# A change to a kernel

A Trainium2 kernel in raw Bass for eight cores. Each change is traced through the code before it is run; then its result is given, and at the end why.

## The inputs

From the reference program:

~~~python
D_MODEL = 1024
BATCH = 4
SEQ = 4096
DEPTH = 1
D_MIX = 2 * D_MODEL
D_POOL = D_MIX // 2
D_MLSTM = D_MIX - D_POOL
POOL_WINDOWS = (2, 4, 8, 16)
N_POOL_GROUPS = len(POOL_WINDOWS)
POOL_GROUP_DIM = D_POOL // N_POOL_GROUPS
N_HEADS = 4
HEAD_DIM = D_MLSTM // N_HEADS
QKV_BLOCK = 4
N_QKV_BLOCKS = D_MLSTM // QKV_BLOCK
CONV_WIDTH = 5
CHUNK = 128
N_DIRS = 2
EPS = 1e-6
NEG_INF = -1e30
def setup_inputs(seed: int = 0) -> dict:
    key = jax.random.key(seed)
    ks = jax.random.split(key, 20)
    nrm = jax.random.normal
    f32 = jnp.float32
    x = nrm(ks[0], (BATCH, SEQ, D_MODEL), f32)
    norm_in_g = 1.0 + 0.1 * nrm(ks[1], (DEPTH, D_MODEL), f32)
    w_in = nrm(ks[2], (DEPTH, D_MODEL, 2 * D_MIX), f32) * D_MODEL ** -0.5
    pool_w = nrm(ks[3], (DEPTH, N_POOL_GROUPS, POOL_GROUP_DIM, POOL_GROUP_DIM), f32) * POOL_GROUP_DIM ** -0.5
    pool_scale = 1.0 + 0.1 * nrm(ks[4], (DEPTH, D_POOL), f32)
    conv_w = nrm(ks[5], (DEPTH, CONV_WIDTH, D_MLSTM), f32) * CONV_WIDTH ** -0.5
    conv_b = 0.01 * nrm(ks[6], (DEPTH, D_MLSTM), f32)
    w_q = nrm(ks[7], (DEPTH, N_QKV_BLOCKS, QKV_BLOCK, QKV_BLOCK), f32) * QKV_BLOCK ** -0.5
    w_k = nrm(ks[8], (DEPTH, N_QKV_BLOCKS, QKV_BLOCK, QKV_BLOCK), f32) * QKV_BLOCK ** -0.5
    w_v = nrm(ks[9], (DEPTH, N_QKV_BLOCKS, QKV_BLOCK, QKV_BLOCK), f32) * QKV_BLOCK ** -0.5
    w_gates = nrm(ks[10], (DEPTH, N_DIRS, 3 * D_MLSTM, 2 * N_HEADS), f32) * (3 * D_MLSTM) ** -0.5
    b_i = 0.1 * nrm(ks[11], (DEPTH, N_DIRS, N_HEADS), f32)
    b_f = jnp.linspace(3.0, 6.0, N_HEADS, dtype=f32) + 0.1 * nrm(ks[12], (DEPTH, N_DIRS, N_HEADS), f32)
    b_gates = jnp.concatenate([b_i, b_f], axis=-1)
    mh_norm_w = 1.0 + 0.1 * nrm(ks[13], (DEPTH, D_MLSTM), f32)
    skip_w = 1.0 + 0.1 * nrm(ks[14], (DEPTH, D_MLSTM), f32)
    w_out = nrm(ks[15], (DEPTH, D_MIX, D_MODEL), f32) * D_MIX ** -0.5
    norm_out_g = 1.0 + 0.1 * nrm(ks[16], (D_MODEL,), f32)
    return {"x": x, "norm_in_g": norm_in_g, "w_in": w_in, "pool_w": pool_w, "pool_scale": pool_scale,
            "conv_w": conv_w, "conv_b": conv_b, "w_q": w_q, "w_k": w_k, "w_v": w_v,
            "w_gates": w_gates, "b_gates": b_gates, "mh_norm_w": mh_norm_w, "skip_w": skip_w,
            "w_out": w_out, "norm_out_g": norm_out_g}
~~~

## The kernel

This version passes the check below. Parts that the changes do not touch are left out, as marked.

~~~python
import numpy as np
import concourse.bass as bass
import concourse.mybir as mybir
from concourse.bass_utils import run_bass_kernel_spmd
F32 = mybir.dt.float32
BF16 = mybir.dt.bfloat16
AF = mybir.ActivationFunctionType
ALU = mybir.AluOpType
D = 1024
SEQ = 4096
NOWN = 2048
EPS = 1e-6
POOL_WINDOWS = (2, 4, 8, 16)
BAND_AT = [0, 130, 262, 398]
BAND_END_AT = [542, 671, 801, 933]
N_BAND = 1072
def merged(*lists):
    placed = []
    for n, elements in enumerate(lists):
        total = sum(w for w, _ in elements) or 1.0
        at = 0.0
        for j, (w, steps) in enumerate(elements):
            placed.append((at / total, n, j, steps))
            at += w
    placed.sort(key=lambda p: p[:3])
    return [s for p in placed for s in p[3]]
def x_list(tiles):
    out = []
    for x in tiles:
        ahead = [("xstat", x + 2)] if x + 2 < 32 else []
        more = [("xdma", x + 3)] if 5 <= x + 3 < 32 else []
        out.append((1.0, [("xn", x)] + ahead))
        out.append((1.0, [("xtr", x)] + more + ([("utst", x // 4)] if x % 4 == 3 and x >= 15 else [])))
    return out
# ... lines 35 to 53 left out
def kv_list(T):
    return [(0.5, [("ct", T), ("vt", T, 0)]), (0.5, [("vt", T, 1), ("va1", T)] + ([("vrst", T)] if T >= 16 else []))]
def scan_list(d, T, kv=()):
    upd = T != (31 if d == 0 else 16)
    out = [(0.6, [("S", 0, T), ("srst", T), ("ctst", T)])] + list(kv) if d == 0 else []
    def u(h):
        return [("U", d, T, h), ("X", d, T, h)] if upd else []
    def cb(h):
        return [("cb", d, T, h)] if upd else []
    def ev(h):
        return [("hf", T, h)] if d == 0 else [("ho", T, h)]
    out.append((0.8, [("B", d, T, 0)]))
    out.append((1.4, [("dn", d, T, 0)] + u(0)))
    out.append((1.4, ev(0) + ev(1) + cb(0) + u(1)))
    out.append((0.8, cb(1) + [("B", d, T, 1)]))
    out.append((1.4, [("dn", d, T, 1)] + u(2)))
    out.append((1.4, ev(2) + ev(3) + cb(2) + u(3)))
    out.append((0.1, cb(3) + ([("hfst", T)] if d == 0 and T < 30 else [])))
    return out
def b_list(b):
    out = [(2.0, [("gate", b), ("gb1", b)]), (3.5, [("gexp", b), ("gln", b)])]
    if b < 4:
        out += [(2.0, [("suf", b)]), (0.8, [("gc", b), ("gz", b)]), (1.0, [("gx", b)])]
        for T in range(4 * b, 4 * b + 4):
            out += kv_list(T)
        out.append((0.8, []))
        for h in range(4):
            out.append((1.0, [("UU", b, h), ("X1", b, h)] + ([("cb", 0, 15, h)] if b == 3 else [])))
        return out
    out += [(0.8, [("gc", b), ("gz", b)]), (1.0, [("gx", b)])]
    out += kv_list(4 * b)
    for T in range(4 * b, 4 * b + 4):
        out += scan_list(0, T, kv_list(T + 1) if T % 4 != 3 else ())
    return out
def px_elements(T):
    return [(1.75, [("px", T, 0)]), (1.75, [("px", T, 1)])]
def bulk_list(p):
    first, second = px_elements(2 * p + 1), px_elements(2 * p) if p >= 8 else []
    if p == 15:
        return first + second + [(1.75, [("mz", p, j)]) for j in range(4)]
    out = first + [(1.75, [("pz", p + 1, 0)]), (1.75, [("pz", p + 1, 1)])]
    out += [(0.35, [("band", p + 1, 0)]), (1.75, [("pz", p + 1, 2)]), (0.35, [("band", p + 1, 1)]), (1.75, [("pz", p + 1, 3)])]
    if p == 7:
        return out + [(0.35, [("band", 8, 2)]), (0.35, [("band", 8, 3)])]
    out += [(0.0, ([("wld", "out2")] if p == 14 else []) + [("ldu", p - 1)]), (0.35, [("band", p + 1, 2)]), second[0], (0.35, [("band", p + 1, 3)]), second[1]]
    return out + [(1.75, [("mz", p, j)]) for j in range(4)]
def fa_list(T):
    return [(2.5, [("bn", T)]), (2.0, [("rs", T)]), (0.5, [("nm", T)]), (2.5, [("hn", T)]), (0.5, [("sct", T)]),
            (1.5, [("hT", T), ("ymt", T)]), (5.0, [("ym", T)])]
def fb_list(T):
    return [(3.5, [("wo", T, 0), ("oo", T, 0)]), (4.5, [("wo", T, 1), ("oo", T, 1)]), (1.5, [("osq", T)]), (1.0, [("os", T)]),
            (1.0, [("outt", T), ("outst", T)])]
def fold_lists(b):
    if b == 0:
        return [(0.3, [("bdt", i)]) for i in range(32)] + [(0.3, [("fold", cc)]) for cc in range(8)] + [(0.3, [("foldev",)])]
    if b == 1:
        return [(1.5, [("aq", h), ("aqev", h)]) for h in range(2)] + [(0.5, [("ldpw",)])]
    if b == 2:
        return [(1.0, [("pws", g)]) for g in range(4)] + [(1.0, [("pfold", i)]) for i in range(4)]
    if b == 3:
        return [(1.0, [("pfold", i)]) for i in range(4, 16)]
    return []
WEIGHTS_AT = {1: [("wld", "pxT")], 2: [("wld", "pz")]}
def order():
    steps = [("xdma", x) for x in range(5)] + [("xstat", 0), ("xstat", 1)]
    steps += [s for _, e in x_list(range(0, 4)) for s in e]
    steps += [("wld", "mx")] + [("cd", j) for j in range(5)]
    steps += [s for _, e in x_list([4]) for s in e]
    for b in range(8):
        steps += WEIGHTS_AT.get(b, [])
        steps += merged(a_list(b), b_list(b - 1) if b > 0 else [], x_list([x for x in range(4 * b + 5, 4 * b + 9) if x < 32]),
                        fold_lists(b))
        if b == 7:
            steps += [("ldu", 14), ("wld", "out")]
    bulk = []
    for p in range(14, 6, -1):
        bulk += bulk_list(p)
    share = sum(w for w, _ in bulk) / 16
    steps += merged(b_list(7), bulk_list(15))
    steps += [("ldx", 30), ("ldx", 29)]
    for T in range(31, 15, -1):
        if T >= 17:
            steps += [("ldc", T - 1), ("ldqv", T - 1)]
        if T == 30:
            steps += [("ldx", 31)]
        if 16 <= T <= 28:
            steps += [("ldx", T)]
        if T == 30:
            steps += [("ldh", 29)]
        if 17 <= T <= 29:
            steps += [("ldh", T - 1)]
        part, w = [], 0.0
        while bulk and (w + bulk[0][0] / 2 <= share * 1.001 or T == 16):
            part.append(bulk.pop(0))
            w += part[-1][0]
        steps += merged(scan_list(1, T) + ([(6.0, [])] if T <= 17 else []), fa_list(T + 1) if T < 31 else [], fb_list(T + 2) if 16 < T < 30 else [], part)
    steps += merged(fa_list(16) + [(3.0, [])], fb_list(18) + fb_list(17)) + [s for _, e in fb_list(16) for s in e]
    return steps
def mm_drain(st):
    kind = st[0]
    return {"mx": ("act", "mx"),
            "conv": ("act", "conv"), "q": ("dve", "q"), "gate": ("dve", "gb1"), "gc": ("act", "gx"), "vt": ("dve", "vt"), "S": ("dve", "SR"), "px": ("act", "px"),
            "pz": ("act", "pz"), "mz": ("act", "mz"), "band": ("dve", "band"), "hT": ("dve", "ymt"), "wo": ("dve", "oo"),
            "aq": ("dve", "aqev"), "pfold": ("act", "pfold")}.get(kind)
class Plan:
    def __init__(self, steps):
        self.steps = steps
        self.nth, self.total = {}, {}
        self.use, self.freed = {}, {"mm": [], "pd": [], "bb": []}
        for st in steps:
            self.total[st[0]] = self.total.get(st[0], 0) + 1
            assert st not in self.nth, st
# ... lines 166 to 182 left out
    def take(self, ring, st, engine, drain):
        self.use[st] = len(self.freed[ring])
        self.freed[ring].append((engine, drain))
class Lane:
    def __init__(self, name, eng, sems, plan):
        self.name, self.eng, self.sems, self.plan = name, eng, sems, plan
        self.seen = {}
    def wait_ge(self, sem, n):
        if n > self.seen.get(sem, 0):
            self.eng.wait_ge(self.sems[sem], n)
            self.seen[sem] = n
    def after(self, engine, *step):
        self.wait_ge(engine + "_" + step[0], self.plan.nth[step])
class Sems(dict):
    def __init__(self, nc):
        super().__init__()
        self.nc = nc
    def __missing__(self, name):
        self[name] = self.nc.alloc_semaphore(name="s_" + name)
        return self[name]
class K:
    pass
def bank_free(pe, ring, depth, st):
    u = pe.plan.use[st]
    if u >= depth:
        engine, drain = pe.plan.freed[ring][u - depth]
        pe.after(engine, *drain)
def mm(lane, k, *st):
    return k.MM[lane.plan.use[st] % 4]
def build_program():
    nc = bass.Bass("TRN2", target_bir_lowering=False)
    k = K()
    def din(name, shape, dt=F32):
        return nc.dram_tensor(name, shape, dt, kind="ExternalInput").ap()
# ... lines 217 to 229 left out
    k.out = nc.dram_tensor("out", [NOWN, D], F32, kind="ExternalOutput").ap()
    def dscr(name, shape, dt):
        return nc.dram_tensor(name, shape, dt, kind="Internal").ap()
# ... lines 233 to 240 left out
    at = [16512]
    def area(size):
        o = at[0]
        at[0] += (size + 31) // 32 * 32
        return o
    def sb(name, shape, dt, offset):
        return nc.alloc_sbuf_tensor_at("sb_" + name, shape, dt, offset=offset)
    def fresh(name, shape, dt):
        n = 1
        for s in shape[1:]:
            n *= s
        return sb(name, shape, dt, area(n * (4 if dt == F32 else 2)))
# ... lines 253 to 255 left out
    k.WPX = fresh("w_px", [128, 8, D], BF16)
    k.WPZ = fresh("w_pz", [128, 8, D], BF16)
    k.CST = fresh("cst", [128, 3 * 128], F32)
    k.IDB = fresh("idb", [128, 128], BF16)
    k.G_OUT = fresh("g_out", [128, D], F32)
    k.BND = fresh("bnd", [128, N_BAND], BF16)
    k.SM = fresh("sm", [128, 80], F32)
    k.GA = fresh("ga", [128, 16, 8], F32)
    k.GF = fresh("gf", [128, 16, 8], F32)
    k.GD = fresh("gd", [128, 16, 8], F32)
    k.W1 = fresh("w1", [128, 4, 4], F32)
    k.DB = fresh("db", [128, 4], F32)
    k.ZG = fresh("zg", [128, 4, 16], F32)
    k.EX = fresh("ex", [128, 4, 8], F32)
    k.SPL = fresh("spl", [128, 4, 8], F32)
    k.SUF = fresh("suf", [128, 5, 4], F32)
    k.ZW = fresh("zw", [128, 4, 8], F32)
    k.MH = fresh("mh", [128, 4], F32)
    k.SSR = fresh("ssr", [128, 16], F32)
    k.SS = fresh("ss", [128, 8], F32)
    k.DN = fresh("dn", [128, 8], F32)
    k.BS = fresh("bs", [128, 4, 6], F32)
    k.MV = fresh("mv", [128, 4, 2], F32)
    k.RS = fresh("rs", [128, 12], F32)
    k.CS = [fresh(f"cs{h}", [128, 2, 257], F32) for h in range(4)]
    k.ST = [fresh(f"st{i}", [128, 4, 128], BF16) for i in range(2)]
    k.SR = fresh("sr", [128, 4, 128], BF16)
    k.JUNK = fresh("junk", [128, D], BF16)
    o_cb, o_hf = area(4 * 2 * 1056), area(12352)
    k.CB = [[sb(f"cb{i}_{h}", [128, 2, 257], BF16, o_cb + (i * 4 + h) * 1056) for h in range(4)] for i in range(2)]
# ... lines 286 to 305 left out
    k.HN = sb("hn", [128, D], BF16, o + 14336)
# ... lines 307 to 331 left out
    k.OO = [sb(f"oo{i}", [128, D], F32, o + i * 4096) for i in range(2)] + [sb("oo2", [128, D], F32, o_oo2)]
# ... lines 333 to 336 left out
    k.MM = [nc.alloc_psum_tensor(f"ps_mm{i}", [128, 512], F32) for i in range(4)]
    k.BB = nc.alloc_psum_tensor("ps_bb", [128, 2, 512], F32)
    k.PD = nc.alloc_psum_tensor("ps_pd", [128, 2, 512], F32)
    k.LF, k.LR, k.ONES = [k.CST[:, i * 128:(i + 1) * 128] for i in range(3)]
    k.CONVB, k.WN, k.SKIP, k.CW, k.GBIAS = k.SM[:, 0:8], k.SM[:, 8:16], k.SM[:, 16:24], k.SM[:, 24:64], k.SM[:, 64:80]
    sems = Sems(nc)
    plan = Plan(order())
    sp_program(Lane("sp", nc.sync, sems, plan), k)
    pool_program(Lane("pool", nc.gpsimd, sems, plan), k)
    act_program(Lane("act", nc.scalar, sems, plan), k)
    dve_program(Lane("dve", nc.vector, sems, plan), k)
    pe_program(Lane("pe", nc.tensor, sems, plan), k)
    for i in range(3):
        nc.sync.wait_ge(sems[f"outst{i}"], 16 * len([T for T in range(16, 32) if T % 3 == i]))
    return nc
def nth_of(T, ring):
    return len([t for t in range(16, T + 1) if t % ring == T % ring])
def sp_program(sp, k):
    s, e = sp.sems, sp.eng
    for kind, *a in sp.plan.steps:
        if kind == "xdma":
            x = a[0]
            if x >= 5:
# ... lines 360 to 397 left out
        elif kind == "ct":
            T = a[0]
# ... lines 400 to 406 left out
        elif kind == "ctst":
            T = a[0]
            sp.wait_ge(f"ct{T % 4}", 16 * (T // 4 + 1))
            e.dma_start(out=k.CT_s[T - 16, :, :], in_=k.CT[T % 4][:]).then_inc(s[f"ctst{T % 4}"], 16)
        elif kind == "srst":
            T = a[0]
            sp.after("dve", "SR", 0, T)
            e.dma_start(out=k.SR_s[T - 16, :, :].rearrange("p (h t) -> p h t", t=128), in_=k.SR[:, :, :]).then_inc(s["srst"], 16)
        elif kind == "vrst":
            T = a[0]
# ... lines 417 to 420 left out
        elif kind == "hfst":
            T = a[0]
            sp.after("act", "hf", T, 3)
            e.dma_start(out=k.HF_s[T - 16, :, :], in_=k.HF[T % 2][:]).then_inc(s[f"hfst{T % 2}"], 16)
        elif kind == "ldpw":
            sp.after("pe", "aq", 1)
            e.dma_start(out=k.PWF[:, :, :], in_=k.pool_w.rearrange("(k p) d -> p k d", p=128)).then_inc(s["c_pw"], 16)
            e.dma_start(out=k.SCL[:], in_=k.bcast[:, 2 * D:3 * D]).then_inc(s["c_pw"], 16)
            e.dma_start(out=k.G_OUT[:], in_=k.bcast[:, D:2 * D]).then_inc(s["c_gout"], 16)
        elif kind == "ldu":
            p = a[0]
# ... lines 432 to 446 left out
        elif kind == "ldc":
            T = a[0]
# ... lines 449 to 455 left out
            sp.wait_ge(f"cst{b % 2}", 16 * ((b - 4) // 2 + 1))
            e.dma_start(out=k.C3[T % 3][:, :, :], in_=k.C_s[b - 4, :, i * 1024:(i + 1) * 1024].rearrange("p (c q) -> p c q", q=128)).then_inc(s[f"ldc{T % 3}"], 16)
        elif kind == "ldqv":
            T = a[0]
# ... lines 460 to 464 left out
            sp.wait_ge(f"qst{b % 2}", 16 * ((b - 4) // 2 + 1))
            e.dma_start(out=k.Q3[T % 2][:, :, :], in_=k.Q_s[b - 4, :, i * 1024:(i + 1) * 1024].rearrange("p (c q) -> p c q", q=128)).then_inc(s[f"ldqv{T % 2}"], 16)
            sp.after("pe", "U", 0, 30, 3)
            if T <= 29:
                sp.after("pe", "U", 1, T + 2, 3)
            sp.wait_ge(f"vrst{T % 2}", 16 * nth_of(T, 2))
            e.dma_start(out=k.VA3[T % 2][:, :, :], in_=k.VAR_s[T - 16, :, :].rearrange("p (h e) -> p h e", e=257)).then_inc(s[f"ldqv{T % 2}"], 16)
            sp.after("pe", "vt", 31, 1)
            sp.after("dve", "xn", 31)
            sp.wait_ge(f"ctst{T % 4}", 16 * (T // 4 - 3))
            e.dma_start(out=k.CT3[T % 2][:], in_=k.CT_s[T - 16, :, :]).then_inc(s[f"ldqv{T % 2}"], 16)
            sp.wait_ge("srst", 16 * (T - 15))
            e.dma_start(out=k.ST[T % 2][:, :, :], in_=k.SR_s[T - 16, :, :].rearrange("p (h t) -> p h t", t=128)).then_inc(s[f"ldqv{T % 2}"], 16)
        elif kind == "ldh":
            T = a[0]
# ... lines 480 to 487 left out
            sp.wait_ge(f"hfst{T % 2}", 16 * nth_of(T, 2))
            e.dma_start(out=k.HF3[(31 - T) % 3][:], in_=k.HF_s[T - 16, :, :]).then_inc(s[f"ldh{(31 - T) % 3}"], 16)
        elif kind == "ldx":
            T = a[0]
# ... lines 492 to 495 left out
                sp.wait_ge("ctst0", 64)
                sp.wait_ge("ctst1", 64)
            elif T == 29:
                sp.after("pe", "vt", 31, 1)
                sp.after("pe", "gate", 7)
                sp.after("pe", "conv", 7, 7)
            else:
                sp.wait_ge(f"outst{T % 3}", 16 * ldx_nth(T + 3))
            e.dma_start(out=k.OO[T % 3][:], in_=k.xl[T * 128:(T + 1) * 128, :]).then_inc(s[f"ldx{T % 3}"], 16)
        elif kind == "outst":
            T = a[0]
            sp.after("dve", "outt", T)
            e.dma_start(out=k.out[(T - 16) * 128:(T - 15) * 128, :], in_=k.OO[T % 3][:]).then_inc(s[f"outst{T % 3}"], 16)
def ct_free(lane, T):
    if T < 20:
        lane.after("pe", "UU", T // 4 - 1 if T < 16 else 3, 3)
    else:
        lane.after("pe", "U", 0, T - 4, 3)
        lane.wait_ge(f"ctst{T % 4}", 16 * ((T - 4) // 4 - 3))
def c_of(lane, k, T):
    if T == 31:
        lane.after("act", "conv", 7, 7)
        return k.CTB[1][:, 3, :, :]
    lane.wait_ge(f"ldc{T % 3}", 16 * (ldx_nth(T) - (1 if T % 3 == 1 else 0)))
    return k.C3[T % 3]
def qv_of(lane, k, T):
    if T == 31:
        lane.after("dve", "q", 7, 7)
        lane.after("dve", "vt", 31, 1)
        lane.after("pool", "va1", 31)
        lane.after("dve", "SR", 0, 31)
        lane.wait_ge("ct3", 128)
        return k.QTB[1][:, 3, :, :], k.VAR[1], k.CT[3], k.SR
    lane.wait_ge(f"ldqv{T % 2}", 64 * ((31 - T) // 2 + (1 - T % 2)))
    return k.Q3[T % 2], k.VA3[T % 2], k.CT3[T % 2], k.ST[T % 2]
def ldx_nth(T):
    return len([t for t in range(T, 32) if t % 3 == T % 3])
def xt_of(x):
    return x if x in (3, 4) else x % 3
def xt_nth(x):
    return len([t for t in range(x + 1) if xt_of(t) == xt_of(x)])
def transposed(x):
    return f"tr{x % 2}", 16 * sum(2 if t >= 4 and t % 4 == 0 else 1 for t in range(x % 2, x + 1, 2))
def wait_u(lane, x):
    lane.wait_ge(*transposed(x))
    if x >= 1:
        lane.wait_ge(*transposed(x - 1))
def pool_program(pool, k):
    s, e = pool.sems, pool.eng
    w_in_v = k.w_in.rearrange("(kc p) c -> p kc c", p=128)
    e.dma_start(out=k.IDB[:], in_=k.ident[:, :], max_dma_last_dim=4096).then_inc(s["c_idb"], 16)
    load_w_mx(pool, k, w_in_v, 0)
    e.memset(k.MH[:], -0.5).then_inc(s["pool_mh"], 1)
    e.memset(k.SUF[:, 3, :], 0.0).then_inc(s["pool_suf3"], 1)
    pool.wait_ge("pool_mh", 1)
    for kind, *a in pool.plan.steps:
        if kind == "xstat":
            x = a[0]
            c = (x % 4) * 4
            pool.after("act", "xstat", x)
            if x >= 4:
                pool.after("dve", "xn", x - 4)
            e.tensor_scalar(out=k.SSR[:, c + 1:c + 2], in0=k.SSR[:, c:c + 1], scalar1=1.0 / D, scalar2=EPS,
                            op0=ALU.mult, op1=ALU.add).then_inc(s["pool_xms"], 1)
            pool.wait_ge("pool_xms", x + 1)
            e.tensor_tensor(out=k.SSR[:, c + 2:c + 3], in0=k.SSR[:, c + 1:c + 2], in1=k.MH[:, 0:1],
                            op=ALU.pow).then_inc(s["pool_xstat"], 1)
        elif kind == "cd":
            j = a[0]
            pool.wait_ge("c_idb", 16)
            pool.wait_ge("c_sm", 16)
            e.tensor_tensor(out=k.CD[:, j * 8:(j + 1) * 8, :], in0=k.IDB[:, :].unsqueeze(1).broadcast_to([128, 8, 128]),
                            in1=k.CW[:, j * 8:(j + 1) * 8].unsqueeze(2).broadcast_to([128, 8, 128]), op=ALU.mult).then_inc(s["pool_cd"], 1)
        elif kind == "edge":
            if a[0] == 0:
# ... lines 571 to 584 left out
        elif kind == "suf":
# ... lines 586 to 589 left out
            e.tensor_copy(out=k.SUF[:, 2, :], in_=k.SPL[:, 3, 0:4])
            e.tensor_tensor(out=k.SUF[:, 1, :], in0=k.SPL[:, 2, 0:4], in1=k.SPL[:, 3, 0:4], op=ALU.add).then_inc(s["pool_sufs"], 1)
            pool.wait_ge("pool_sufs", n + 1)
            e.tensor_tensor(out=k.SUF[:, 0, :], in0=k.SPL[:, 1, 0:4], in1=k.SUF[:, 1, :], op=ALU.add).then_inc(s["pool_sufs"], 1)
            pool.wait_ge("pool_sufs", n + 2)
            e.tensor_tensor(out=k.SUF[:, 4, :], in0=k.SPL[:, 0, 0:4], in1=k.SUF[:, 0, :], op=ALU.add).then_inc(s["pool_suf"], 1)
        elif kind == "va1":
            T = a[0]
# ... lines 598 to 609 left out
        elif kind == "wld":
# ... lines 611 to 624 left out
            else:
# ... lines 626 to 631 left out
                else:
                    pool.wait_ge("utst1", 80)
                    pool.after("pe", "pz", 15, 3)
                    pool.after("pe", "mz", 15, 3)
                    parts = ((4, 9),)
                for k0, k1 in parts:
                    e.dma_start(out=k.WO[:, k0:k1, :], in_=w_out_v[:, k0:k1, :], max_dma_last_dim=4096).then_inc(s["c_wo"], 16)
        elif kind == "rs":
            T = a[0]
            pool.after("dve", "bn", T)
            if T < 31:
                pool.after("act", "hn", T + 1)
            n = 31 - T
            e.tensor_scalar_add(out=k.RS[:, 0:4], in0=k.MV[:, :, 1], scalar1=EPS).then_inc(s["pool_rs1"], 1)
            pool.wait_ge("pool_rs1", n + 1)
            e.tensor_tensor(out=k.RS[:, 4:8], in0=k.RS[:, 0:4], in1=k.MH[:, 0:4], op=ALU.pow).then_inc(s["pool_rs"], 1)
        elif kind == "sct":
            T = a[0]
            c = c_of(pool, k, T)
            if T == 31:
                pool.wait_ge("cst1", 32)
            e.tensor_tensor(out=c[:, :, :], in0=c[:, :, :], in1=k.SKIP.unsqueeze(2).broadcast_to([128, 8, 128]),
                            op=ALU.mult).then_inc(s["pool_sct"], 1)
        elif kind == "ym":
            T = a[0]
            p, t = T // 2, (T % 2) * 128
            pool.after("pool", "sct", T)
            pool.after("dve", "ymt", T)
            e.tensor_tensor(out=k.TT[:, :, :], in0=k.TT[:, :, :], in1=c_of(pool, k, T)[:, :, :], op=ALU.add).then_inc(s["pool_tadd"], 1)
            pool.wait_ge("pool_tadd", 32 - T)
            pool.after("act", "mz", p, 3)
            if T <= 29:
                pool.after("pe", "wo", T + 2, 1)
            else:
                pool.after("pe", "B", 0, 31, 1)
                pool.wait_ge("qst1", 32)
            e.tensor_tensor(out=k.YM[T % 2][:, :, :], in0=k.TT[:, :, :], in1=k.SMZ[p % 2][:, :, t:t + 128], op=ALU.mult).then_inc(s["pool_ym"], 1)
        elif kind == "os":
            T = a[0]
            n = 31 - T
            pool.after("act", "osq", T)
            if T < 31:
                pool.after("dve", "outt", T + 1)
            e.tensor_scalar(out=k.SS[:, 1:2], in0=k.SS[:, 0:1], scalar1=1.0 / D, scalar2=EPS,
                            op0=ALU.mult, op1=ALU.add).then_inc(s["pool_os1"], 1)
            pool.wait_ge("pool_os1", n + 1)
            e.tensor_tensor(out=k.SS[:, 2:3], in0=k.SS[:, 1:2], in1=k.MH[:, 0:1], op=ALU.pow).then_inc(s["pool_os"], 1)
def load_w_mx(pool, k, w_in_v, j):
    pool.eng.dma_start(out=k.WMX[:, :, j * 256:(j + 1) * 256], in_=w_in_v[:, :, 2 * D + j * 256:2 * D + (j + 1) * 256],
                       max_dma_last_dim=4096).then_inc(pool.sems[f"c_wmx{j}"], 16)
def vaf_free(lane, T):
    if 4 <= T < 20:
        lane.after("pe", "UU", T // 4 - 1 if T < 16 else 3, 3)
    elif T >= 20:
        lane.after("pe", "B", 0, T - 4, 1)
        lane.after("pe", "U", 0, T - 4, 3)
def var_free(lane, T):
    if T >= 18:
        lane.wait_ge(f"vrst{T % 2}", 16 * nth_of(T - 2, 2))
    else:
        lane.after("pe", "gc", 3)
        lane.after("pe", "pfold", 15)
def act_program(act, k):
    s, e = act.sems, act.eng
    for kind, *a in act.plan.steps:
        if kind == "xstat":
# ... lines 698 to 702 left out
            if x >= 1:
                act.after("act", "xstat", x - 1)
            e.activation(out=k.JUNK[:], in_=k.XT[xt_of(x)][:], func=AF.Square, accum_out=k.SSR[:, c:c + 1]).then_inc(s["act_xstat"], 1)
        elif kind == "mxh":
            cc = a[0]
            act.after("pe", "mxh", cc)
            e.activation(out=k.MXT[0][:, cc, 2:4], in_=k.BB[:, cc % 2, 0:2], func=AF.Copy).then_inc(s["act_mxh"], 1)
        elif kind == "mx":
            b, cc = a
# ... lines 712 to 717 left out
            n = 510 if b == 7 else 512
            e.activation(out=k.MXT[b % 2][:, cc, 4:4 + n], in_=mm(act, k, kind, *a)[:, 0:n], func=AF.Copy).then_inc(s["act_mx"], 1)
        elif kind == "conv":
            b, cc = a
            act.after("pe", "conv", b, cc)
            act.wait_ge("c_sm", 16)
            if b >= 2:
                act.after("pe", "gate", b - 2)
                act.wait_ge("ct3", 16 * (b - 1))
            if b >= 6:
                act.after("pe", "S", 0, 4 * (b - 2) + 3)
# ... lines 729 to 731 left out
        elif kind == "gexp":
            b = a[0]
            act.after("dve", "gb1", b)
            e.activation(out=k.EX[:, :, :], in_=k.ZG[:, :, 8:16], func=AF.Exp, scale=-1.0).then_inc(s["act_gexp"], 1)
        elif kind == "gln":
            b = a[0]
            act.after("act", "gexp", b)
            e.activation(out=k.SPL[:, :, :], in_=k.EX[:, :, :], func=AF.Ln, bias=1.0).then_inc(s["act_gln"], 1)
        elif kind == "gx":
            b = a[0]
            GP = mm(act, k, "gc", b)
            act.after("dve", "gz", b)
            if b < 4:
# ... lines 745 to 748 left out
                e.activation(out=k.W1[:, :, :], in_=k.ZW[:, :, 0:4], func=AF.Exp)
                e.activation(out=k.DB[:], in_=GP[:, 16:20], func=AF.Exp, scale=-1.0).then_inc(s["act_gx"], 1)
            else:
                o = 4 * (b - 4)
# ... lines 753 to 757 left out
        elif kind == "cb":
            d, T, h = a
            if T == 15:
                act.after("dve", "X1", 3, h)
                act.after("pe", "pfold", 15)
                e.activation(out=k.CB[1][h][:, :, :], in_=k.CS[h][:, :, :], func=AF.Copy).then_inc(s["act_cb"], 1)
                continue
            act.after("dve", "X", d, T, h)
# ... lines 766 to 784 left out
        elif kind == "px":
# ... lines 786 to 789 left out
            else:
                act.after("pe", "band", (T + 4) // 2, 3)
            e.activation(out=k.PX[T % 5][:, half * 512:(half + 1) * 512], in_=mm(act, k, kind, *a)[:], func=AF.Copy).then_inc(s["act_px"], 1)
        elif kind == "pz":
            p, j = a
# ... lines 795 to 799 left out
            e.activation(out=k.SPZ[j % 2][:, :, :], in_=mm(act, k, kind, *a)[:].rearrange("p (c t) -> p c t", t=256),
                         func=AF.Silu).then_inc(s["act_pz"], 1)
        elif kind == "mz":
            p, j = a
            act.after("pe", "mz", p, j)
            if p >= 14:
                act.after("pe", "S", 0, 27)
                act.after("pe", "q", 6, 7)
                act.after("pe", "gate", 6)
                act.wait_ge("cst0", 32)
            else:
                act.after("pool", "ym", 2 * (p + 2))
            e.activation(out=k.SMZ[p % 2][:, 2 * j:2 * j + 2, :], in_=mm(act, k, kind, *a)[:].rearrange("p (c t) -> p c t", t=256),
                         func=AF.Silu).then_inc(s["act_mz"], 1)
        elif kind == "pfold":
            i = a[0]
            act.after("pe", "pfold", i)
            e.activation(out=k.WPX[:, i // 2, (i % 2) * 512:(i % 2 + 1) * 512], in_=mm(act, k, kind, i)[:], func=AF.Copy).then_inc(s["act_pfold"], 1)
        elif kind == "hn":
            T = a[0]
            act.after("dve", "nm", T)
            if T < 31:
                act.after("pe", "hT", T + 1)
            else:
                act.after("pe", "q", 7, 7)
            for h in range(4):
                op = e.activation(out=k.HN[:, h * 256:(h + 1) * 256], in_=k.HF3[(31 - T) % 3][:, h * 256:(h + 1) * 256], func=AF.Identity,
                                  scale=k.RS[:, 4 + h:5 + h], bias=k.RS[:, 8 + h:9 + h])
            op.then_inc(s["act_hn"], 1)
        elif kind == "osq":
            T = a[0]
            act.after("dve", "oo", T, 1)
            if T < 31:
                act.after("pool", "os", T + 1)
                act.after("act", "osq", T + 1)
            e.activation(out=k.JUNK[:], in_=k.OO[T % 3][:], func=AF.Square, accum_out=k.SS[:, 0:1]).then_inc(s["act_osq"], 1)
def wait_ut_free(lane, x):
    b = x // 4
    if b == 2:
        lane.after("pe", "mxh", 7)
    elif b > 2:
        lane.after("pe", "mx", b - 2, 7)
    if b >= 5:
        lane.wait_ge(f"utst{b % 2}", {5: 16, 6: 32, 7: 48}[b])
def dve_program(dve, k):
    s, e = dve.sems, dve.eng
    for kind, *a in dve.plan.steps:
        if kind == "xn":
# ... lines 848 to 854 left out
            e.scalar_tensor_tensor(out=k.XN[x % 2][:], in0=k.XT[xt_of(x)][:], scalar=k.SSR[:, c + 2:c + 3], in1=k.G_IN[:],
                                   op0=ALU.mult, op1=ALU.mult).then_inc(s["dve_xn"], 1)
        elif kind == "bdt":
            i = a[0]
            dve.wait_ge("c_w4", 32)
            dst = k.BDT[:, i, :] if i < 24 else k.BDV[:, i - 24, :]
            e.tensor_tensor(out=dst.rearrange("p (n q) -> p n q", q=4), in0=k.W4[:, i, :].unsqueeze(1).broadcast_to([128, 32, 4]),
                            in1=k.BMASK[:, :, :], op=ALU.mult).then_inc(s["dve_bdt"], 1)
        elif kind == "foldev":
            dve.after("pe", "fold", 7)
            e.tensor_copy(out=k.WF[:, :, :], in_=k.PD[:, 0, 0:256].rearrange("p (k q) -> p k q", q=16)).then_inc(s["dve_foldev"], 1)
        elif kind == "aqev":
            h = a[0]
            dve.after("pe", "aq", h)
            e.tensor_scalar(out=k.AQ[:, 4 * h:4 * h + 4, :], in0=mm(dve, k, "aq", h)[:].rearrange("p (c q) -> p c q", q=128),
                            scalar1=1.0 / 16, scalar2=None, op0=ALU.mult).then_inc(s["dve_aqev"], 1)
        elif kind == "pws":
            g = a[0]
            dve.wait_ge("c_pw", 32)
            dve.after("pe", "aq", 1)
            e.tensor_tensor(out=k.PWS[:, 2 * g:2 * g + 2, :], in0=k.PWF[:, 2 * g:2 * g + 2, :],
                            in1=k.SCL[:, g * 256:(g + 1) * 256].unsqueeze(1).broadcast_to([128, 2, 256]), op=ALU.mult).then_inc(s["dve_pws"], 1)
        elif kind == "q":
            b, cc = a
# ... lines 879 to 886 left out
        elif kind == "gb1":
# ... lines 888 to 891 left out
            e.tensor_tensor(out=k.ZG[:, :, :], in0=mm(dve, k, "gate", b)[:, 0:64].rearrange("p (t g) -> p t g", g=16),
                            in1=k.GBIAS.unsqueeze(1).broadcast_to([128, 4, 16]), op=ALU.add).then_inc(s["dve_gb1"], 1)
        elif kind == "gz":
            b = a[0]
            GP = mm(dve, k, "gc", b)
# ... lines 897 to 934 left out
        elif kind == "S":
# ... lines 936 to 941 left out
            e.tensor_tensor(out=k.ST[T % 2][:, :, :], in0=scores, in1=k.LF.unsqueeze(1).broadcast_to([128, 4, 128]),
                            op=ALU.mult).then_inc(s["dve_S"], 1)
            dve.wait_ge("srst", 16 * (T - 16))
            e.tensor_tensor(out=k.SR[:, :, :], in0=scores, in1=k.LR.unsqueeze(1).broadcast_to([128, 4, 128]),
                            op=ALU.mult).then_inc(s["dve_SR"], 1)
        elif kind == "dn":
            d, T, j = a
# ... lines 949 to 954 left out
            dve.wait_ge("dve_dn1", 2 * n - 1)
            e.scalar_tensor_tensor(out=dn, in0=den, scalar=-1.0, in1=dn, op0=ALU.mult, op1=ALU.max).then_inc(s["dve_dn1"], 1)
            dve.wait_ge("dve_dn1", 2 * n)
            e.reciprocal(out=k.DN[:, 4 + 2 * j:6 + 2 * j], in_=k.DN[:, 2 * j:2 * j + 2]).then_inc(s["dve_dn"], 1)
# ... lines 959 to 976 left out
        elif kind == "ho":
            T, h = a
            HF = k.HF3[(31 - T) % 3]
# ... lines 980 to 982 left out
            else:
                dve.wait_ge(f"ldh{(31 - T) % 3}", 16 * ((31 - T) // 3 + (1 if T % 3 == 2 else 0)))
            e.scalar_tensor_tensor(out=HF[:, h * 256:(h + 1) * 256], in0=k.BB[:, h % 2, 0:256], scalar=k.DN[:, 4 + h:5 + h],
                                   in1=HF[:, h * 256:(h + 1) * 256], op0=ALU.mult, op1=ALU.add).then_inc(s["dve_ho"], 1)
        elif kind == "bn":
            T = a[0]
            HF = k.HF3[(31 - T) % 3]
            dve.after("dve", "ho", T, 3)
            if T < 31:
                dve.after("dve", "nm", T + 1)
            for h in range(4):
                op = e.bn_stats(out=k.BS[:, h, :], in_=HF[:, h * 256:(h + 1) * 256])
            op.then_inc(s["dve_bns"], 1)
            dve.wait_ge("dve_bns", 32 - T)
            for h in range(4):
                op = e.bn_aggr(out=k.MV[:, h, :], in_=k.BS[:, h, :])
            op.then_inc(s["dve_bn"], 1)
        elif kind == "nm":
            T = a[0]
            dve.after("pool", "rs", T)
            e.scalar_tensor_tensor(out=k.RS[:, 8:12], in0=k.MV[:, :, 0], scalar=-1.0, in1=k.RS[:, 4:8],
                                   op0=ALU.mult, op1=ALU.mult).then_inc(s["dve_nm"], 1)
        elif kind == "ymt":
            T = a[0]
            dve.after("pe", "hT", T)
            if T < 31:
                dve.after("pool", "ym", T + 1)
            else:
                dve.after("pe", "vt", 31, 1)
                dve.after("pe", "gate", 7)
                dve.after("pe", "conv", 7, 7)
            e.tensor_tensor(out=k.TT[:, :, :], in0=mm(dve, k, "hT", T).bitcast(BF16).rearrange("p (c q) -> p c q", q=128),
                            in1=k.WN.unsqueeze(2).broadcast_to([128, 8, 128]), op=ALU.mult).then_inc(s["dve_ymt"], 1)
        elif kind == "band":
            p, j = a
            dve.after("pe", "band", p, j)
            dve.after("act", "pz", p, j)
            if p >= 14:
                dve.after("pe", "B", 0, 27, 1)
# ... lines 1022 to 1024 left out
            else:
                dve.after("pe", "wo", 2 * (p + 3), 1)
            e.tensor_tensor(out=k.YPT[ypt_of(p)][:, 2 * j:2 * j + 2, :], in0=mm(dve, k, kind, *a)[:].rearrange("p (c t) -> p c t", t=256),
                            in1=k.SPZ[j % 2][:, :, :], op=ALU.mult).then_inc(s["dve_band"], 1)
        elif kind == "oo":
            T, half = a
            cols = slice(half * 512, (half + 1) * 512)
            dve.after("pe", "wo", T, half)
            dve.wait_ge(f"ldx{T % 3}", 16 * ldx_nth(T))
            e.tensor_tensor(out=k.OO[T % 3][:, cols], in0=mm(dve, k, "wo", T, half)[:], in1=k.OO[T % 3][:, cols], op=ALU.add).then_inc(s["dve_oo"], 1)
        elif kind == "outt":
            T = a[0]
            dve.after("pool", "os", T)
            dve.after("dve", "oo", T, 1)
            dve.after("act", "osq", T)
            dve.wait_ge("c_gout", 16)
            e.scalar_tensor_tensor(out=k.OO[T % 3][:], in0=k.OO[T % 3][:], scalar=k.SS[:, 2:3], in1=k.G_OUT[:],
                                   op0=ALU.mult, op1=ALU.mult).then_inc(s["dve_outt"], 1)
def ypt_of(p):
    return (15 - p) % 3
def u_of(lane, k, p):
    if p == 15:
        wait_u(lane, 31)
        return k.UT[1][:, :, 256:512]
    lane.wait_ge(f"ldu{p % 2}", 16 * ((15 - p) // 2 + (1 if p % 2 == 0 else 0)))
    return k.UTP[p % 2]
def pe_program(pe, k):
    s, e = pe.sems, pe.eng
    for st in pe.plan.steps:
        kind, a = st[0], st[1:]
# ... lines 1055 to 1232 left out
        elif kind in ("pz", "mz"):
# ... lines 1234 to 1244 left out
        elif kind == "band":
# ... lines 1246 to 1251 left out
            for c2 in range(2):
                cc = 2 * j + c2
                o = c2 * 256
                def part(t, lo, hi, col):
                    return e.matmul(ps[:, o + lo:o + hi], lhsT=k.PX[t % 5][:, cc * 128:(cc + 1) * 128], rhs=k.BND[:, col:col + hi - lo],
                                    start=(c2 == 0 and t == 2 * p), stop=(c2 == 1 and t == 2 * p - 1), skip_group_check=True)
# ... lines 1258 to 1265 left out
        elif kind == "hT":
            T = a[0]
# ... lines 1268 to 1303 left out
def _pvec(v):
    return np.ascontiguousarray(np.asarray(v, np.float32).reshape(-1, 128).T)
_CACHE = {}
def _prep_inputs(x, norm_in_g, w_in, pool_w, pool_scale, conv_w, conv_b, w_q, w_k, w_v, w_gates, b_gates,
# ... lines 1308 to 1321 left out
    bcast = np.concatenate([np.tile(v[None, :], (128, 1)) for v in (f(norm_in_g)[0], f(norm_out_g), f(pool_scale)[0])], 1)
    maps = []
    for core in range(8):
        b, half = core // 2, core % 2
# ... lines 1326 to 1333 left out
        small = np.concatenate([_pvec(f(conv_b)[0]), _pvec(f(mh_norm_w)[0]), _pvec(f(skip_w)[0]), _pvec(cw.reshape(-1)),
                                np.tile(bias16[None, :], (128, 1))], 1)
# ... lines 1336 to 1349 left out
        b, half = core // 2, core % 2
# ... lines 1351 to 1357 left out
~~~

## The check

Each version is built for the chip and then run in the instruction-level simulator with its race detector on. The run must end, and the outputs must be finite and agree with the reference within bounds. A version can fail by a data race, a semaphore race, a deadlock, NaN or inf, wrong values, a read of memory that it has not written, or a refusal by the build. The simulator fills memory that was never written with NaN and refuses most reads of bytes that still belong to an earlier tile. The race detector takes semaphore waits and drains, with what follows from them, as order. Queue order serves between TensorE's matmuls and transposes, except in the row-tile case below; on another engine it does not order a compute instruction's write after an earlier compute instruction's read, whatever the distance. It also counts as data races, when nothing orders them, two engines on one PSUM bank and 32-partition quadrant, reads included; two matmuls from different row tiles of one tiling mode into one bank and quadrant; and two Pool instructions in which different Q7 cores both read or both write the same 16 partitions, the cores being counted from each operand's start partition. A wait on an engine's compute instruction covers its earlier compute instructions. Most reads of SBUF or PSUM bytes last written under another tensor's name are refused, padding included.

## Change 1, to the kernel above

~~~diff
--- before.py
+++ after.py
@@ -98,11 +98,27 @@
     out += [(0.0, ([("wld", "out2")] if p == 14 else []) + [("ldu", p - 1)]), (0.35, [("band", p + 1, 2)]), second[0], (0.35, [("band", p + 1, 3)]), second[1]]
     return out + [(1.75, [("mz", p, j)]) for j in range(4)]
 def fa_list(T):
-    return [(2.5, [("bn", T)]), (2.0, [("rs", T)]), (0.5, [("nm", T)]), (2.5, [("hn", T)]), (0.5, [("sct", T)]),
-            (1.5, [("hT", T), ("ymt", T)]), (5.0, [("ym", T)])]
+    return [(2.5, [("sct", T), ("bn", T)]), (2.5, [("rs", T)]), (4.2, [("hn", T)]), (1.5, [("hT", T), ("ymt", T)]), (5.0, [("ym", T)])]
 def fb_list(T):
     return [(3.5, [("wo", T, 0), ("oo", T, 0)]), (4.5, [("wo", T, 1), ("oo", T, 1)]), (1.5, [("osq", T)]), (1.0, [("os", T)]),
             (1.0, [("outt", T), ("outst", T)])]
+def last_tiles(bulk):
+    pieces = [s for _, e in bulk for s in e]
+    assert sorted(pieces) == sorted([("px", 15, i) for i in range(2)] + [(n, 8, j) for n in ("pz", "band") for j in range(4)]), pieces
+    placed = [(0.0, [("ldx", 17), ("ldh", 16)])]
+    for T, at in ((17, (0.1, 1.2, 2.8, 4.6, 5.8, 7.2, 8.4)), (16, (9.2, 10.0, 10.3, 11.8, 12.6, 13.0, 14.0))):
+        placed += [(t, e) for t, (_, e) in zip(at, scan_list(1, T))]
+    for T, at in ((18, (0.0, 2.0, 4.0, 6.3, 11.0)), (17, (9.0, 10.5, 12.5, 15.0, 18.2)), (16, (14.6, 17.0, 19.5, 22.5, 24.0))):
+        placed += [(t, e) for t, (_, e) in zip(at, fa_list(T))]
+    for T, at in ((19, (2.0, 7.0, 10.5, 12.2, 14.0)), (18, (19.5, 23.0, 27.0, 27.2, 29.0)), (17, (26.8, 30.4, 34.2, 34.4, 36.5))):
+        placed += [(t, e) for t, (_, e) in zip(at, fb_list(T))]
+    placed += [(14.1, [("ldx", 16)])]
+    placed += [(t, [("px", 15, i)]) for i, t in enumerate((0.3, 5.0))]
+    placed += [(t, [("pz", 8, j)]) for j, t in enumerate((10.3, 12.0, 14.2, 16.5))]
+    placed += [(t, [("band", 8, j)]) for j, t in enumerate((13.6, 16.0, 18.3, 18.8))]
+    placed += [(34.0, [("wo", 16, 0), ("oo", 16, 0), ("osqh", 0), ("osh",)]), (37.5, [("wo", 16, 1), ("oo", 16, 1), ("osqh", 1), ("os", 16)])]
+    placed += [(40.0, [("outth", 0), ("outsth", 0), ("outth", 1), ("outsth", 1)])]
+    return [s for _, e in sorted(placed, key=lambda p: p[0]) for s in e]
 def fold_lists(b):
     if b == 0:
         return [(0.3, [("bdt", i)]) for i in range(32)] + [(0.3, [("fold", cc)]) for cc in range(8)] + [(0.3, [("foldev",)])]
@@ -131,23 +147,22 @@
     share = sum(w for w, _ in bulk) / 16
     steps += merged(b_list(7), bulk_list(15))
     steps += [("ldx", 30), ("ldx", 29)]
-    for T in range(31, 15, -1):
-        if T >= 17:
-            steps += [("ldc", T - 1), ("ldqv", T - 1)]
+    for T in range(31, 16, -1):
+        steps += [("ldc", T - 1), ("ldqv", T - 1)]
+        if T == 17:
+            steps += last_tiles(bulk)
+            break
         if T == 30:
-            steps += [("ldx", 31)]
-        if 16 <= T <= 28:
+            steps += [("ldx", 31), ("ldh", 29)]
+        if T <= 28:
             steps += [("ldx", T)]
-        if T == 30:
-            steps += [("ldh", 29)]
-        if 17 <= T <= 29:
+        if T <= 29:
             steps += [("ldh", T - 1)]
         part, w = [], 0.0
-        while bulk and (w + bulk[0][0] / 2 <= share * 1.001 or T == 16):
+        while bulk and w + bulk[0][0] / 2 <= share * 1.001:
             part.append(bulk.pop(0))
             w += part[-1][0]
-        steps += merged(scan_list(1, T) + ([(6.0, [])] if T <= 17 else []), fa_list(T + 1) if T < 31 else [], fb_list(T + 2) if 16 < T < 30 else [], part)
-    steps += merged(fa_list(16) + [(3.0, [])], fb_list(18) + fb_list(17)) + [s for _, e in fb_list(16) for s in e]
+        steps += merged(scan_list(1, T), fa_list(T + 1) if T < 31 else [], fb_list(T + 2) if T < 30 else [], part)
     return steps
 def mm_drain(st):
     kind = st[0]
@@ -270,7 +285,7 @@
     k.SPL = fresh("spl", [128, 4, 8], F32)
     k.SUF = fresh("suf", [128, 5, 4], F32)
     k.ZW = fresh("zw", [128, 4, 8], F32)
-    k.MH = fresh("mh", [128, 4], F32)
+    k.MH = fresh("mh", [128, 8], F32)
     k.SSR = fresh("ssr", [128, 16], F32)
     k.SS = fresh("ss", [128, 8], F32)
     k.DN = fresh("dn", [128, 8], F32)
@@ -347,7 +362,7 @@
     dve_program(Lane("dve", nc.vector, sems, plan), k)
     pe_program(Lane("pe", nc.tensor, sems, plan), k)
     for i in range(3):
-        nc.sync.wait_ge(sems[f"outst{i}"], 16 * len([T for T in range(16, 32) if T % 3 == i]))
+        nc.sync.wait_ge(sems[f"outst{i}"], 16 * len([T for T in range(16, 32) if T % 3 == i]) + (16 if i == 1 else 0))
     return nc
 def nth_of(T, ring):
     return len([t for t in range(16, T + 1) if t % ring == T % ring])
@@ -502,6 +517,11 @@
             else:
                 sp.wait_ge(f"outst{T % 3}", 16 * ldx_nth(T + 3))
             e.dma_start(out=k.OO[T % 3][:], in_=k.xl[T * 128:(T + 1) * 128, :]).then_inc(s[f"ldx{T % 3}"], 16)
+        elif kind == "outsth":
+            half = a[0]
+            cols = slice(half * 512, (half + 1) * 512)
+            sp.after("dve", "outth", half)
+            e.dma_start(out=k.out[0:128, cols], in_=k.OO[1][:, cols]).then_inc(s["outst1"], 16)
         elif kind == "outst":
             T = a[0]
             sp.after("dve", "outt", T)
@@ -545,9 +565,10 @@
     w_in_v = k.w_in.rearrange("(kc p) c -> p kc c", p=128)
     e.dma_start(out=k.IDB[:], in_=k.ident[:, :], max_dma_last_dim=4096).then_inc(s["c_idb"], 16)
     load_w_mx(pool, k, w_in_v, 0)
-    e.memset(k.MH[:], -0.5).then_inc(s["pool_mh"], 1)
+    e.memset(k.MH[:, 0:4], -0.5).then_inc(s["pool_mh"], 1)
+    e.memset(k.MH[:, 4:8], -1.0).then_inc(s["pool_mh"], 1)
     e.memset(k.SUF[:, 3, :], 0.0).then_inc(s["pool_suf3"], 1)
-    pool.wait_ge("pool_mh", 1)
+    pool.wait_ge("pool_mh", 2)
     for kind, *a in pool.plan.steps:
         if kind == "xstat":
             x = a[0]
@@ -643,13 +664,19 @@
                 pool.after("act", "hn", T + 1)
             n = 31 - T
             e.tensor_scalar_add(out=k.RS[:, 0:4], in0=k.MV[:, :, 1], scalar1=EPS).then_inc(s["pool_rs1"], 1)
-            pool.wait_ge("pool_rs1", n + 1)
-            e.tensor_tensor(out=k.RS[:, 4:8], in0=k.RS[:, 0:4], in1=k.MH[:, 0:4], op=ALU.pow).then_inc(s["pool_rs"], 1)
+            e.tensor_tensor(out=k.RS[:, 8:12], in0=k.MV[:, :, 0], in1=k.MH[:, 4:8], op=ALU.mult).then_inc(s["pool_rs1"], 1)
+            pool.wait_ge("pool_rs1", 2 * n + 2)
+            e.tensor_tensor(out=k.RS[:, 4:8], in0=k.RS[:, 0:4], in1=k.MH[:, 0:4], op=ALU.pow).then_inc(s["pool_rs2"], 1)
+            pool.wait_ge("pool_rs2", n + 1)
+            e.tensor_tensor(out=k.RS[:, 8:12], in0=k.RS[:, 8:12], in1=k.RS[:, 4:8], op=ALU.mult).then_inc(s["pool_rs"], 1)
         elif kind == "sct":
             T = a[0]
             c = c_of(pool, k, T)
             if T == 31:
                 pool.wait_ge("cst1", 32)
+                pool.wait_ge("ct3", 128)
+                pool.after("pe", "S", 0, 31)
+                pool.after("pe", "gate", 7)
             e.tensor_tensor(out=c[:, :, :], in0=c[:, :, :], in1=k.SKIP.unsqueeze(2).broadcast_to([128, 8, 128]),
                             op=ALU.mult).then_inc(s["pool_sct"], 1)
         elif kind == "ym":
@@ -666,6 +693,19 @@
                 pool.after("pe", "B", 0, 31, 1)
                 pool.wait_ge("qst1", 32)
             e.tensor_tensor(out=k.YM[T % 2][:, :, :], in0=k.TT[:, :, :], in1=k.SMZ[p % 2][:, :, t:t + 128], op=ALU.mult).then_inc(s["pool_ym"], 1)
+        elif kind == "osh":
+            pool.after("act", "osqh", 0)
+            e.tensor_scalar(out=k.SS[:, 6:7], in0=k.SS[:, 4:5], scalar1=1.0 / D, scalar2=EPS,
+                            op0=ALU.mult, op1=ALU.add).then_inc(s["pool_osh"], 1)
+        elif kind == "os" and a[0] == 16:
+            pool.after("act", "osqh", 1)
+            pool.after("dve", "outt", 17)
+            e.tensor_scalar(out=k.SS[:, 7:8], in0=k.SS[:, 5:6], scalar1=1.0 / D, scalar2=None, op0=ALU.mult).then_inc(s["pool_os1"], 1)
+            pool.after("pool", "osh")
+            pool.wait_ge("pool_os1", 16)
+            e.tensor_tensor(out=k.SS[:, 1:2], in0=k.SS[:, 6:7], in1=k.SS[:, 7:8], op=ALU.add).then_inc(s["pool_os1"], 1)
+            pool.wait_ge("pool_os1", 17)
+            e.tensor_tensor(out=k.SS[:, 2:3], in0=k.SS[:, 1:2], in1=k.MH[:, 0:1], op=ALU.pow).then_inc(s["pool_os"], 1)
         elif kind == "os":
             T = a[0]
             n = 31 - T
@@ -817,7 +857,7 @@
             e.activation(out=k.WPX[:, i // 2, (i % 2) * 512:(i % 2 + 1) * 512], in_=mm(act, k, kind, i)[:], func=AF.Copy).then_inc(s["act_pfold"], 1)
         elif kind == "hn":
             T = a[0]
-            act.after("dve", "nm", T)
+            act.after("pool", "rs", T)
             if T < 31:
                 act.after("pe", "hT", T + 1)
             else:
@@ -826,6 +866,12 @@
                 op = e.activation(out=k.HN[:, h * 256:(h + 1) * 256], in_=k.HF3[(31 - T) % 3][:, h * 256:(h + 1) * 256], func=AF.Identity,
                                   scale=k.RS[:, 4 + h:5 + h], bias=k.RS[:, 8 + h:9 + h])
             op.then_inc(s["act_hn"], 1)
+        elif kind == "osqh":
+            half = a[0]
+            cols = slice(half * 512, (half + 1) * 512)
+            act.after("dve", "oo", 16, half)
+            act.after("act", "osq", 17)
+            e.activation(out=k.JUNK[:, cols], in_=k.OO[1][:, cols], func=AF.Square, accum_out=k.SS[:, 4 + half:5 + half]).then_inc(s["act_osqh"], 1)
         elif kind == "osq":
             T = a[0]
             act.after("dve", "oo", T, 1)
@@ -989,7 +1035,7 @@
             HF = k.HF3[(31 - T) % 3]
             dve.after("dve", "ho", T, 3)
             if T < 31:
-                dve.after("dve", "nm", T + 1)
+                dve.after("pool", "rs", T + 1)
             for h in range(4):
                 op = e.bn_stats(out=k.BS[:, h, :], in_=HF[:, h * 256:(h + 1) * 256])
             op.then_inc(s["dve_bns"], 1)
@@ -997,11 +1043,6 @@
             for h in range(4):
                 op = e.bn_aggr(out=k.MV[:, h, :], in_=k.BS[:, h, :])
             op.then_inc(s["dve_bn"], 1)
-        elif kind == "nm":
-            T = a[0]
-            dve.after("pool", "rs", T)
-            e.scalar_tensor_tensor(out=k.RS[:, 8:12], in0=k.MV[:, :, 0], scalar=-1.0, in1=k.RS[:, 4:8],
-                                   op0=ALU.mult, op1=ALU.mult).then_inc(s["dve_nm"], 1)
         elif kind == "ymt":
             T = a[0]
             dve.after("pe", "hT", T)
@@ -1032,6 +1073,14 @@
             dve.after("pe", "wo", T, half)
             dve.wait_ge(f"ldx{T % 3}", 16 * ldx_nth(T))
             e.tensor_tensor(out=k.OO[T % 3][:, cols], in0=mm(dve, k, "wo", T, half)[:], in1=k.OO[T % 3][:, cols], op=ALU.add).then_inc(s["dve_oo"], 1)
+        elif kind == "outth":
+            half = a[0]
+            cols = slice(half * 512, (half + 1) * 512)
+            dve.after("pool", "os", 16)
+            dve.after("dve", "oo", 16, half)
+            dve.after("act", "osqh", half)
+            e.scalar_tensor_tensor(out=k.OO[1][:, cols], in0=k.OO[1][:, cols], scalar=k.SS[:, 2:3], in1=k.G_OUT[:, cols],
+                                   op0=ALU.mult, op1=ALU.mult).then_inc(s["dve_outth"], 1)
         elif kind == "outt":
             T = a[0]
             dve.after("pool", "os", T)
~~~

### Trace

1. The hunks in order:
 - `fa_list`: drops `nm`, moves `sct` in front of `bn`.
 - `last_tiles`: places the steps of tiles 19 to 16 by explicit times and sorts them.
 - `order`: stops the loop at T=17 and calls `last_tiles`.
 - `MH`: grows to 8 columns, with -1.0 in columns 4 to 7; the wait on `pool_mh` becomes 2.
 - Final SP wait: `outst1` gains 16.
 - `outsth`: two half stores of `OO[1]`.
 - `rs`: Pool also forms `RS[:, 8:12]`; `pool_rs1` gets two increments per tile, `pool_rs2` is new.
 - `sct`: three more waits at T=31.
 - `osh` and `os` 16: new Pool work on `SS` columns 4 to 7 and 1, 2.
 - `hn`, `bn`: wait on `pool_rs` in place of `dve_nm`; the DVE `nm` is gone.
 - `osqh` (ACT) and `outth` (DVE): halves of tile 16.

2. MH: `area` rounds to 32 bytes, so 16 bytes and 32 bytes both take 32; no later address moves. Two memsets increment `pool_mh` to 2 and the wait is 2, so both column groups are written before any pow or mult reads them.

3. Does `rs` order its own reads and writes? T=31, n=0: the two first ops bring `pool_rs1` to 2 and the wait is 2*0+2 = 2. The pow then brings `pool_rs2` to 1, the wait is 1, and the last mult raises `pool_rs` to 1. T=24, n=7: waits are 16 and 8. T=16, n=15: 32 and 16. Each wait equals all increments issued by then, so no other increment can meet it.

4. Old readers at the next `rs`: `RS[:, 0:4]` was read by the previous pow, whose `pool_rs2` was waited on. `RS[:, 4:8]` and `RS[:, 8:12]` are read by the previous mult and by `hn`; `pool.after("act", "hn", T + 1)` closes that, since `hn` itself waits on `pool_rs`. The two first ops read MV from the same start partition, hence with the same Q7 cores.

5. MV and BS after `nm` is removed: `bn` waits on `dve.after("pool", "rs", T + 1)`, which covers the earlier Pool reads of MV. BS read by the earlier `bn_aggr` is ordered too, because `rs` waited on `dve_bn`. The removed `nm` wait leaves no consumer of `dve_nm` in the printed lines.

6. `sct` earlier: for T=31 the buffer is `CTB[1][:, 3]`, written in place. Printed waits cover conv 7,7 (in `c_of`), the store `cst1`, the transposing load `ct3` at 128, `S` 0,31 and `gate` 7 on PE. The bodies of `S`, `q`, `ct` and `ldc` are left out; PE matmuls complete in program order by the Trainium skill's page "TensorE: Matmul & The Clock Gate", so a wait on `S` 0,31 covers `q` steps placed before it. For T<31 the buffer `C3[T % 3]` is guarded by `ldc`. Nothing printed shows a gap.

7. `last_tiles`, first half. `fa_list` has 5 elements, matched with 5 times. `fa(18)`: `sct`/`bn` 0.0, `rs` 2.0, `hn` 4.0, `hT`/`ymt` 6.3, `ym` 11.0. `fa(17)`: 9.0, 10.5, 12.5, 15.0, 18.2. `fa(16)`: 14.6, 17.0, 19.5, 22.5, 24.0. `rs` 17 needs `hn` 18 (4.0 before 10.5); `hn` 17 needs `hT` 18 (6.3 before 12.5); `ymt` 17 at 15.0 needs `ym` 18 at 11.0; `rs` 16 at 17.0 needs `hn` 17 at 12.5; `hn` 16 at 19.5 needs `hT` 17 at 15.0. `bn` 17 at 9.0 needs `ho` 17,3 at 7.2, and `bn` 16 at 14.6 needs `ho` 16,3 at 13.0. All producers come first.

8. Output side. `fb_list(19)`: 2.0, 7.0, 10.5, 12.2, 14.0. `ldx` 16 at 14.1 waits on `outst1` through `ldx_nth(19)`, after `outst` 19 at 14.0. `fb_list(18)`: 19.5, 23.0, 27.0, 27.2, 29.0. `fb_list(17)` pairs (26.8, 30.4, 34.2, 34.4, 36.5) with `wo`/`oo` 0, `wo`/`oo` 1, `osq`, `os`, `outt`/`outst`. So `("osq", 17)` stands at 34.2 and `("os", 17)` at 34.4.

9. Tile 16's first half is placed as `(34.0, [("wo", 16, 0), ("oo", 16, 0), ("osqh", 0), ("osh",)])`. Is `osqh` 0 issued after everything it waits for? The sort is by time alone, `sorted(placed, key=lambda p: p[0])`, so 34.0 comes before 34.2. ACT's stream therefore has `osqh` 0 first and `osq` 17 after it.

10. `osqh` executes `act.after("act", "osq", 17)`, a wait for `act_osq` at `nth[("osq", 17)]`. The `osq` steps are 31, 30, ..., 18, 17, so that value is 15. The only printed increments come from `osq` itself, `then_inc(s["act_osq"], 1)`. Before `osqh` 0, tiles 31 to 18 give 14. `seen` holds at most 14, so the wait is really emitted. The fifteenth increment belongs to `osq` 17, which lies behind this wait on the same ACT queue. ACT takes its instructions in order (strict FIFO by the Trainium skill's page "PSUM — Partial Sum Buffer"), so the wait can never be met.

11. Can another engine supply it, or could the plan reorder? `act_program` iterates `act.plan.steps`; part of Plan's `__init__` is left out, yet `self.steps = steps` is printed. No other printed step increments `act_osq`. The stuck ACT also blocks Pool: `osh` waits on `osqh` 0 and precedes `os` 17, so `outt` 17, `outst` 17 and all of tile 16's stores never run. SP's end wait on `outst1` needs both halves of tile 16 and stays unmet.

12. The other new steps: `osqh` 1 at 37.5 would come after `osq` 17. In `os` 16 the counts fit: 15 increments of `pool_os1` from tiles 31 to 17, then 16 and 17. `SS[:, 1:2]` and `SS[:, 2:3]` are freed by `outt` 17. `outth` waits for `os` 16 and for each half's `osqh`, and the total of `outst1` is five tiles with T%3 == 1 (16, 19, 22, 25, 28) plus one, matching two half stores. These do not rescue the order in step 9.

13. Forecast: the certain fault is ACT waiting at `osqh` 0 for its own later `osq` 17, on every schedule. No printed access before it shows a race or an illegal operand; the left-out bodies leave a little room for an earlier report. The version should stop in a deadlock near the end of the run.

Verdict before the run: it deadlocks (chance of passing: 2 in 100).

### Result

The version deadlocked.

~~~text
DeadlockException: Deadlock detected!
simulate(): machine quiescent with 4 timeline(s) still parked — deadlock:
  Core 0: ACT waits for an instruction of its own.
  Core 0: ACT is stuck at I-2849 (EventSemaphore, just before kernel.py:874): s_act_osq (Sem205) is 14 and must be >= 15. ACT I-2852 (Activation, kernel.py:881) would add 1, but comes 3 instructions after this wait, on the same engine.
  Core 0: PL is stuck at I-1498 (EventSemaphore, just before kernel.py:698): s_act_osqh (Sem209) is 0 and must be >= 1. ACT I-2850 (Activation, kernel.py:874) would add 1, but comes 1 instruction after I-2849, where ACT is stuck; 1 more instruction would add to it.
  Core 0: DVE is stuck at I-4860 (EventSemaphore, just before kernel.py:1090): s_pool_os (Sem207) is 14 and must be >= 15. PL I-1504 (TensorTensor, kernel.py:718) would add 1, but comes 6 instructions after I-1498, where PL is stuck; 1 more instruction would add to it.
  Core 0: SP is stuck at I-805 (EventSemaphore, just before kernel.py:528): s_dve_outt (Sem167) is 14 and must be >= 15. DVE I-4863 (TensorScalarPtr, kernel.py:1090) would add 1, but comes 3 instructions after I-4860, where DVE is stuck.
~~~

## Trying a fix

Step 10 found it: ACT stops at I-2849 with s_act_osq at 14, needing 15, while I-2852, the osq of tile 17, comes 3 instructions later. Step 9 gives the times, 34.0 against 34.2. Moving osq earlier keeps the wait that orders the two JUNK writes.

~~~diff
--- before.py
+++ after.py
@@ -111,5 +111,5 @@
     for T, at in ((18, (0.0, 2.0, 4.0, 6.3, 11.0)), (17, (9.0, 10.5, 12.5, 15.0, 18.2)), (16, (14.6, 17.0, 19.5, 22.5, 24.0))):
         placed += [(t, e) for t, (_, e) in zip(at, fa_list(T))]
-    for T, at in ((19, (2.0, 7.0, 10.5, 12.2, 14.0)), (18, (19.5, 23.0, 27.0, 27.2, 29.0)), (17, (26.8, 30.4, 34.2, 34.4, 36.5))):
+    for T, at in ((19, (2.0, 7.0, 10.5, 12.2, 14.0)), (18, (19.5, 23.0, 27.0, 27.2, 29.0)), (17, (26.8, 30.4, 33.8, 34.4, 36.5))):
         placed += [(t, e) for t, (_, e) in zip(at, fb_list(T))]
     placed += [(14.1, [("ldx", 16)])]
~~~

At 33.8, osq of tile 17 follows its oo at 30.4 and os of tile 18 at 27.2, and precedes osqh 0. Pool then takes osh at 34.0 and os 17 at 34.4; osh waits only on ACT, so no new cycle forms. Counts, addresses and PSUM turns stay the same. The half stores and the sums in SS have not run yet, and a race there could still show, though their printed waits look complete. Chance of passing: 90 in 100.

The patched version passed the check.

The pass confirms that the deadlock is gone and that the half stores and the sums in `SS` run clean; the patched version was not run on a chip. The patch cures the fault by plan order alone and keeps every wait. It leaves `osh` at 34.0 ahead of `os` 17 at 34.4, so tile 17's scale still stands on Pool behind tile 16's first half; a time for `os` 17 between 33.8 and 34.0 would part them.

## Why change 1 failed

An engine cannot pass its own wait to reach the increment that meets it. The code emits each engine's stream in plan order, and the Trainium skill's PSUM page makes ScalarE's queue strict FIFO, so a chip would hang too (not run). Before the change `order` appended `fb_list(16)` after the merge that held `fb_list(17)`, which put tile 17's `osq` ahead of tile 16's.

The trace in hindsight. The forecast was right, for the true cause. Steps 9 and 10 decided it, and step 11 foresaw Pool stuck at `osh` with tile 17's output behind it. Step 12 has one false count: six tiles from 16 to 31 have T%3 == 1, since tile 31 belongs with 16, 19, 22, 25 and 28. The end wait on `outst1` therefore asks for 7 times 16, which five whole stores (tiles 31, 28, 25, 22 and 19) and the two half stores supply; the forecast did not rest on it. Steps 6 and 11 rested partly on left-out lines. The patched version leaves `rs`, `sct` and the `pool_os1` counts untouched, so the simulator accepts them there. The early `sct` at tile 31 on a chip stays unsettled by any run.

To carry over. When steps of several tiles are merged by hand-written times, check for each wait on a step of the same engine that the step it names stands before the waiter in the sorted plan: by a smaller time or, at equal times, by being placed first, since the sort keeps ties in order. Waits across engines must not close a cycle either.
